# A change to a kernel

A Trainium2 kernel in raw Bass. Each change is traced through the code before it is run; then its result is given, and at the end why.

## The inputs

From the reference program:

~~~python
D_MODEL = 1024
BATCH = 1
SEQ = 2048
DEPTH = 2
DEC_BATCH = 8
DEC_SEQ = 1
PAST_LEN = 512
PAGE_SIZE = 128
N_A = DEPTH // 2
N_B = DEPTH - N_A
H_A = 4
DK_A = D_MODEL // 2 // H_A
DV_A = D_MODEL // H_A
DK_TOT = H_A * DK_A
DV_TOT = H_A * DV_A
GATE_RANK = 16
GATE_TAU = 16.0
GLA_CHUNK = 64
GLA_IN = 2 * DK_TOT + 2 * DV_TOT + GATE_RANK
HD_B = 64
H_B = D_MODEL // HD_B
D_B = H_B * HD_B
KV_OUT = 2 * D_B + H_B
Q_BLOCK = 128
EPS = 1e-6
kernel_name = "yoco_gla_fox_decoder_step"
_drawn_inputs = setup_inputs
def setup_inputs(seed: int = 0) -> dict:
    key = jax.random.key(seed)
    ks = jax.random.split(key, 32)
    f32 = jnp.float32
    n_pages = PAST_LEN // PAGE_SIZE
    used = DEC_BATCH * n_pages
    n_pool = used + (used + 3) // 4
    nrm = lambda k, shape, s: jax.random.normal(k, shape, f32) * s
    page_table = jax.random.permutation(ks[0], n_pool)[:used].reshape(DEC_BATCH, n_pages).astype(jnp.int32)
    return {
        "x_prompt": nrm(ks[1], (BATCH, SEQ, D_MODEL), 1.0),
        "x_sample": nrm(ks[2], (DEC_BATCH, DEC_SEQ, D_MODEL), 1.0),
        "c_prompt": nrm(ks[3], (BATCH, D_MODEL), 1.0),
        "c_sample": nrm(ks[4], (DEC_BATCH, D_MODEL), 1.0),
        "state_gla": nrm(ks[5], (N_A, DEC_BATCH, H_A, DK_A, DV_A), 1.0),
        "cache_k": nrm(ks[6], (n_pool, PAGE_SIZE, H_B, HD_B), 1.0),
        "cache_v": nrm(ks[7], (n_pool, PAGE_SIZE, H_B, HD_B), 1.0),
        "cache_logf": jax.nn.log_sigmoid(3.5 + nrm(ks[8], (n_pool, PAGE_SIZE, H_B), 1.5)),
        "page_table": page_table,
        "ada_w": nrm(ks[9], (DEPTH, D_MODEL, 3 * D_MODEL), 0.5 * D_MODEL ** -0.5),
        "ada_b": nrm(ks[10], (DEPTH, 3 * D_MODEL), 0.02),
        "gla_w_in": nrm(ks[11], (N_A, D_MODEL, GLA_IN), D_MODEL ** -0.5),
        "gla_w_g2": nrm(ks[12], (N_A, GATE_RANK, DK_TOT), GATE_RANK ** -0.5),
        "gla_b_g": nrm(ks[13], (N_A, DK_TOT), 0.1),
        "gla_onorm": 1.0 + nrm(ks[14], (N_A, DV_A), 0.02),
        "gla_w_out": nrm(ks[15], (N_A, DV_TOT, D_MODEL), DV_TOT ** -0.5),
        "kv_ada_w": nrm(ks[16], (D_MODEL, 2 * D_MODEL), 0.5 * D_MODEL ** -0.5),
        "kv_ada_b": nrm(ks[17], (2 * D_MODEL,), 0.02),
        "w_kv": nrm(ks[18], (D_MODEL, KV_OUT), D_MODEL ** -0.5),
        "b_f": jax.random.uniform(ks[19], (H_B,), f32, 1.0, 6.0),
        "k_norm": 1.0 + nrm(ks[20], (HD_B,), 0.02),
        "fox_w_in": nrm(ks[21], (N_B, D_MODEL, 2 * D_B), D_MODEL ** -0.5),
        "q_norm": 1.0 + nrm(ks[22], (N_B, HD_B), 0.02),
        "fox_w_out": nrm(ks[23], (N_B, D_B, D_MODEL), D_B ** -0.5),
    }
def setup_inputs(seed=0):
    import zlib
    import numpy as np
    out = dict(_drawn_inputs(seed))
    spreads = {}
    factors = {'cache_logf': 3.871, 'gla_onorm': 8.0, 'k_norm': 2.93, 'q_norm': 8.0}
    for name, (base, spread) in spreads.items():
        noise = np.random.default_rng([zlib.crc32(name.encode()), seed]).standard_normal(out[name].shape)
        drawn = base * np.exp(spread * noise) if base else spread * noise
        out[name] = __import__('jax').numpy.asarray(drawn.astype(out[name].dtype))
    for name, factor in factors.items():
        out[name] = (out[name] * factor).astype(out[name].dtype)
    return out
~~~

## The kernel

This version passes the check below. Parts that the changes do not touch are left out, as marked.

~~~python
from contextlib import ExitStack
import concourse.bass as bass
from concourse import mybir
P = 128
NB = 512
F32 = mybir.dt.float32
F32R = mybir.dt.float32r
BF16 = mybir.dt.bfloat16
I32 = mybir.dt.int32
ALU = mybir.AluOpType
ACT = mybir.ActivationFunctionType
AX = mybir.AxisListType
ds = bass.ds
# ... lines 14 to 22 left out
    g.ident = g.keep("ident", [P, P], F32)
    g.ident16 = g.keep("ident16", [P, P], BF16)
    g.eps = g.keep("eps", [P, 1], F32)
    g.one = g.keep("one", [P, 1], F32)
# ... lines 27 to 45 left out
def modulation_phase(nc, g):
    D, K, NC = g.D, g.K, g.NS + 1
# ... lines 48 to 55 left out
    with ExitStack() as st:
        sb = lambda n, s, d=F32: st.enter_context(nc.sbuf_tensor(n, s, d))
# ... lines 58 to 75 left out
        with nc.Block() as block:
            @block.sync
            def _(sp):
# ... lines 79 to 88 left out
                at = 0
# ... lines 90 to 207 left out
def projection_phase(nc, g, name, x_rows, x_sample, shift_block, scale_block, plan, loads=(), gate=None):
    D, K, T, NT, NS, NC = g.D, g.K, g.T, g.NT, g.NS, g.NS + 1
    HD = g.HD
    UB = NT + 1
    ROUNDS = NT // LINES
    NG = T // NB
# ... lines 214 to 220 left out
    with ExitStack() as st:
        sb = lambda n, s, d=F32: st.enter_context(nc.sbuf_tensor(f"{name}_{n}", s, d))
        sem = lambda n: g.sem(f"{name}_{n}")
# ... lines 224 to 357 left out
        with nc.Block() as block:
# ... lines 359 to 678 left out
            def _(pool):
# ... lines 680 to 695 left out
                pool.tensor_tensor(hs_lo[:, :, 0:NS], f_tile[0][:, 0:K * NS].rearrange("p (k c) -> p k c", c=NS),
                                   hs_hi[:, :, 0:NS].bitcast(F32), ALU.subtract).then_inc(lo_done, 1)
# ... lines 698 to 714 left out
def split_output_weight(act, dve, w_raw, w_hi, w_lo, w_loaded, hi_done, ready, K, row_scale=None, scaled=None):
# ... lines 716 to 722 left out
    if dve is not None:
        if row_scale is not None:
            dve.wait_ge(w_loaded, 16)
            for k in range(K):
                dve.tensor_scalar(w_raw[:, k, :], w_raw[:, k, :], row_scale[k], None, ALU.mult).then_inc(scaled, 1)
# ... lines 728 to 731 left out
def gla_phase(nc, g):
    D, K, NT, NS, HA, DV = g.D, g.K, g.NT, g.NS, g.HA, g.DV
    Q4, HALF = P // 4, P // 2
    NC = NS + 1
    with ExitStack() as st:
        sb = lambda n, s, d=F32: st.enter_context(nc.sbuf_tensor(f"gl_{n}", s, d))
        sem = lambda n: g.sem(f"gl_{n}")
# ... lines 739 to 752 left out
        S = sb("S", [P, HA, DV])
# ... lines 754 to 789 left out
        with nc.Block() as block:
            @block.sync
            def _(sp):
# ... lines 793 to 799 left out
                def load_sg(c):
                    sp.dma_start(sg[:, :], g.sg_gla[ds(c * P, P), :]).then_inc(sg_loaded, 16)
                def load_v(c):
                    sp.dma_start(v[:, :], g.v_gla[ds(c * P, P), :]).then_inc(v_loaded, 16)
                def store_x1(c):
                    sp.dma_start(g.x1[ds(c * P, P), :], y[:, :]).then_inc(x1_stored, 16)
                def step(c, first, last):
# ... lines 807 to 815 left out
                    sp.dma_start(x[:, :], g.i.x_prompt[0, ds(c * P, P), :]).then_inc(x_loaded, 16)
# ... lines 817 to 824 left out
                sp.dma_start(gate[:, :], g.mods[0:1, G0:G0 + D].broadcast_to([P, D])).then_inc(gate_loaded, 16)
# ... lines 826 to 833 left out
                def load_s(s):
# ... lines 835 to 838 left out
                    sp.dma_start(v_all[u], g.v_gla_s[s:s + 1, :].broadcast_to([P, HA * DV])).then_inc(v_all_loaded[u], 16)
# ... lines 840 to 853 left out
            def _(pe):
                def attend(c):
                    pe.wait_ge(att_in_ready, c + 1)
                    for hh in range(HA):
                        a = ps_att[:, hh * P:(hh + 1) * P]
                        pe.matmul(a, k_far[:, hh, :], q_far[:, hh, :], start=True, stop=False, skip_group_check=True)
                        for i in range(2):
                            lo = slice(2 * i * Q4, (2 * i + 1) * Q4)
                            hi = slice((2 * i + 1) * Q4, (2 * i + 2) * Q4)
# ... lines 863 to 933 left out
            def _(act):
# ... lines 935 to 952 left out
                def norm_scale(c, rows=P):
# ... lines 954 to 958 left out
                    act.activation(ln_ms[0:rows, :], stats[0:rows, :], ACT.Ln, scale=1.0 / DV,
                                   bias=g.eps[0:rows, :]).then_inc(stat_chain, 1)
# ... lines 961 to 987 left out
            def _(dve):
# ... lines 989 to 1015 left out
                def mask(c):
                    dve.wait_ge(att_full, c + 1)
                    dve.tensor_tensor(att[:, :, :], ps_att[:, :].rearrange("p (h c) -> p h c", c=P),
                                      g.keep_le[:, :].unsqueeze(1).broadcast_to([P, HA, P]), ALU.mult).then_inc(att_ready, 1)
# ... lines 1020 to 1033 left out
                def low(c):
                    for a in range(2):
                        dve.wait_ge(oT_hi_done, 2 * c + a + 1)
                        dve.tensor_tensor(oT_lo[:, 4 * a:4 * a + 4, :], ps_oT[a], oT_hi[:, 4 * a:4 * a + 4, :].bitcast(F32),
                                          ALU.subtract).then_inc(oT_lo_done, 1)
                def finish(c, x_tile, gate_tile, y_tile, rows=P):
# ... lines 1040 to 1046 left out
                    dve.tensor_tensor(y_tile[0:rows, :], y_tile[0:rows, :], x_tile[0:rows, :], ALU.add).then_inc(y_done, 1)
# ... lines 1048 to 1080 left out
                for s in range(NS):
# ... lines 1082 to 1087 left out
                    for hh in range(HA):
                        cols, at = slice(hh * DV, (hh + 1) * DV), hh * NS + s
# ... lines 1090 to 1092 left out
                    for hh in range(HA):
                        cols, at = slice(hh * DV, (hh + 1) * DV), hh * NS + s
# ... lines 1095 to 1100 left out
                dve.tensor_tensor(oT_lo[:, :, 0:NS], g.bank[4][:, 0:K * NS].rearrange("p (k c) -> p k c", c=NS),
                                  oT_hi[:, :, 0:NS].bitcast(F32), ALU.subtract).then_inc(oT_lo_done, 2)
# ... lines 1103 to 1115 left out
def fox_projections(nc, g):
    with ExitStack() as st:
# ... lines 1118 to 1121 left out
        projection_phase(nc, g, "fox", g.x1, g.x1_s, g.mod_fox, g.mod_fox + g.K, plan,
                         [(norm, g.i.q_norm[0:1, :].broadcast_to([P, g.HD]))])
def attention_phase(nc, g):
    T, NT, HD, HB, NG = g.T, g.NT, g.HD, g.HB, g.T // NB
    R = NB // P
    exp_units = [(G, i) for G in range(NG) for i in range(R * G + R)]
    UN = len(exp_units)
    units_to = lambda G: R * (G + 1) * (G + 2) // 2
    PAIRS = HB // 2
    PG = g.PAGES
# ... lines 1132 to 1140 stand in the diff
                  21: (NEXT, "turn", 2, 0), 23: (NEXT, "m_row", 0, 0), 25: (NEXT, "turn", 2, 1),
                  26: (OWN, "sum", 2, 0), 28: (OWN, "spread", 2, 0), 30: (NEXT, "m_row", 1, 0),
                  32: (NEXT, "turn", 3, 0), 35: (NEXT, "turn", 3, 1), UN: (NEXT, "m_row", 2, 0)}
    def slots_with(*whose):
        slots, n_turn = [[] for _ in range(UN + 1)], 0
        for e, (who, (kind, a, b)) in max_slots:
            if who in whose:
                slots[e].append((who, kind, a, b, e + AHEAD - (UN if who == NEXT else 0)))
                if e + 1 == len(max_slots) or (a, b) in ((R * G + R - 1, G) for G in range(NG)):
# ... lines 1150 to 1156 left out
    for f in [("turn", 0, 0), ("turn", 0, 1), ("turn", 1, 0)] + ahead[0:2] + [("turn", 1, 1)] + ahead[2:4] + \
            [("m_max", 0, 0), ("turn", 2, 0)] + ahead[4:6] + [("m_row", 0, 0)] + ahead[6:8] + [("turn", 2, 1)] + ahead[8:12] + \
            [("m_max", 1, 0), ("turn", 3, 0)] + ahead[12:15] + [("m_row", 1, 0)] + ahead[15:18] + [("turn", 3, 1)] + \
            ahead[18:24] + [("m_max", 2, 0), ("m_row", 2, 0)]:
        first_slots.append((OWN,) + f + ((n_max if f[0] == "max" else FIRST),))
        n_max += f[0] == "max"
        FIRST += f[0] in ("turn", "m_row")
    start_slots, AT_START = slots_with(OWN, NEXT)
    mid_slots, EACH = slots_with(LAST, OWN, NEXT)
    end_slots, _ = slots_with(LAST, OWN)
# ... lines 1167 to 1172 stand in the diff
        sem = lambda n: g.sem(f"at_{n}")
        rows = [sb(f"{n}_rows", [P, NT, P]) for n in "qk"]
# ... lines 1175 to 1181 stand in the diff
        p_sum = [sb(f"p_sum{s}", [P, 2, NB]) for s in range(2)]
# ... lines 1183 to 1189 stand in the diff
        table = sb("table", [1, g.NS * PG], I32)
        half = [slice(0, HD), slice(HD, P)]
        lf, F, in_tile = v[0][0:HB, :, :], v[1][0:HB, :, :], hi[1][1][0:HB, :].bitcast(F32).rearrange("p (t c) -> p t c", c=P)
        f_parts = hi[0][1][0:HB, :], lo[0][1][0:HB, :]
        totals, tile_ones = sb("totals", [HB, NT]), sb("tile_ones", [HB, NT])
        logf_turned, logf_kept, sums_made, sums_stored = sem("logf_turned"), sem("logf_kept"), sem("sums_made"), sem("sums_stored")
        sum_masks = sem("sum_masks")
# ... lines 1197 to 1202 stand in the diff
        st_full, p_ready, p_used, p_added = sem("st_full"), sem("p_ready"), sem("p_used"), sem("p_added")
        o_copied, spread_ready = sem("o_copied"), sem("spread_ready")
        o_stored = [sem(f"o_stored{s}") for s in range(2)]
        table_loaded, lf_loaded = sem("table_loaded"), sem("lf_loaded")
# ... lines 1207 to 1210 left out
        pair_of = lambda b: bank(b, 2).rearrange("p (a c) -> p a c", a=2)
        bank_st, bank_max, bank_o, bank_turn = (0, 2), 4, bank(6), bank(7)
# ... lines 1213 to 1238 left out
            with eng.Fori(0, PAIRS // 2 - 1) as j:
                step(j, 1)
                step(j + 1, 0)
            step(PAIRS // 2 - 1, 1)
# ... lines 1243 to 1251 stand in the diff
        with nc.Block() as block:
            @block.sync
            def _(sp):
                def load_rows(j, u):
                    for tile, src in zip(rows, (g.q_fox, g.k_rows)):
                        sp.dma_start(tile[:, :, :], src.rearrange("(t p) n -> p t n", p=P)[:, :, ds((2 * j + u) * P, P)])\
                            .then_inc(rows_loaded, 16)
                def load_v(j, u):
                    sp.dma_start(v[u][:, :, :], g.v_rows.rearrange("(t p) n -> p t n", p=P)
                                 [:, :, ds((2 * j + u) * P, P)]).then_inc(v_loaded[u], 16)
                def load_f(j, u):
# ... lines 1263 to 1268 stand in the diff
                def filler(j, u, base, kind, G, b, n):
                    if kind != "m_row":
                        return
                    sp.wait_ge(turn_used, base + n + 1 + 1)
                    for a in range(2):
                        for row, src in ((0, m_hi), (1, m_lo)):
                            at = a * HD + row
                            sp.dma_start(more[0][u][at:at + 1, G * NB:(G + 1) * NB].bitcast(F32)
                                         .rearrange("a (r c) -> a r c", c=P), src[a * R:(a + 1) * R, :].bitcast(F32))\
# ... lines 1278 to 1284 stand in the diff
                    sp.dma_start(g.lf_pages[:, w, ds((2 * j + u) * HB, HB)],
                                 g.i.cache_logf[ds(number, 1)].rearrange("a s h -> (a s) h")).then_inc(lf_loaded, 16)
                    sp.wait_ge(page_done, PG * (2 * j + u) + w + 1)
                    sp.dma_start(page[w % 2][:, :], g.i.cache_k[ds(number, 1)].rearrange("a s h d -> (a s) (h d)"))\
                        .then_inc(page_loaded[w % 2], 16)
                def step(j, u):
                    is_more = not is_last(j, u)
                    if is_more:
                        nxt = following(j, u)
                        sp.wait_ge(turn_full, before(j, u))
                        load_rows(*nxt)
                        sp.wait_ge(max_full, UN * (2 * j + u) + AHEAD + 1)
                        if is_first(j, u):
                            sp.wait_ge(cleared, len(clears))
                        load_f(*nxt)
                        load_v(*nxt)
# ... lines 1301 to 1306 stand in the diff
                            elif kind != "sum":
                                filler(*whose(who, j, u), before(j, u), kind, a, b, n)
                        if e in (page_at[1], page_at[3]):
                            load_page(j, u, 2 + (e == page_at[3]))
                        if is_more and e in (page_at[5], page_at[7]):
                            load_page(*nxt, (e == page_at[7]) * 1)
                sp.dma_start(table[:, :], g.i.page_table.rearrange("(a b) n -> a (b n)", a=1)).then_inc(table_loaded, 16)
                load_rows(0, 0)
                load_q_sample(0, 0)
                sp.wait_ge(sums_made, 5)
                load_v(0, 0)
# ... lines 1318 to 1324 stand in the diff
                    filler(0, 0, 0, kind, a, b, n)
                sp.wait_ge(table_loaded, 16)
                load_page(0, 0, 0)
                load_page(0, 0, 1)
                run_steps(sp, step)
                for who, kind, a, b, n in tail_slots:
                    if kind == "spread":
                        store_o(PAIRS // 2 - 1, 1, AFTER, a, n)
                sp.wait_ge(lf_loaded, 16 * g.NS * PG)
                for s in range(2):
                    sp.wait_ge(o_stored[s], 16 * (PAIRS * NG // 2 + 1))
            @block.tensor
            def _(pe):
# ... lines 1338 to 1341 left out
                def two_heads(bank_at, cols, left, right, l_cols, r_cols, first, last):
                    for a in range(2):
                        mm = pe.matmul(bank(bank_at + a)[:, cols], left[half[a], l_cols], right[half[a], r_cols],
                                       start=first, stop=last, skip_group_check=True)
                    return mm
                def turn(j, u, base, a, b, n, at=bank_turn, spare=0):
                    if (a, b) == (0, 0):
                        pe.wait_ge(rows_loaded, 32 * (2 * j + u) + 32)
                    pe.wait_ge(turn_used, base + n + 1 - spare)
                    for r in range(R):
                        mm = pe.transpose(at[:, r * P:(r + 1) * P], rows[b][:, R * a + r, :], g.ident[:, :])
# ... lines 1353 to 1368 stand in the diff
                    pe.matmul(at[0:2 * R, 0:P], m[:, :], g.ident[:, :], start=True, stop=True).then_inc(turn_full, 1)
                def sums(j, u, base, G, n):
                    pe.wait_ge(p_added, UN * (2 * j + u) + units_to(G) + PT)
                    pe.wait_ge(turn_used, base + n + 1)
                    for r in range(R):
                        for a in range(2):
                            mm = pe.matmul(bank_turn[:, 2 * r + a:2 * r + a + 1], p_sum[G % 2][:, a, r * P:(r + 1) * P], ones[:, :],
                                           start=True, stop=True)
                    mm.then_inc(turn_full, 1)
# ... lines 1378 to 1388 stand in the diff
                def logits(j, u, e):
                    G, i = exp_units[e]
                    skip = max(0, i - R * G) * P
                    keys, queries, cols = slice(i * P, (i + 1) * P), slice(G * NB + skip, (G + 1) * NB), slice(skip, NB)
                    b = bank_st[e % 2]
                    two_heads(b, cols, hi[1][u], hi[0][u], keys, queries, i < R * G, False)
                    two_heads(b, cols, hi[1][u], lo[0][u], keys, queries, False, False)
                    two_heads(b, cols, lo[1][u], hi[0][u], keys, queries, False, False)
                    two_heads(b, cols, more[1][u], more[0][u], keys, queries, False, True).then_inc(st_full, 1)
                def weigh_v(j, u, e):
# ... lines 1399 to 1404 left out
                    pe.wait_ge(p_ready, UN * h + e + 1 + 2)
# ... lines 1406 to 1419 left out
                def unit(j, u, e):
# ... lines 1421 to 1427 left out
                    for at, t, c, n in maxes:
                        if c == t // R:
                            max_wait(*at, t, c, n)
# ... lines 1431 to 1433 left out
                    for at, t, c, n in maxes:
                        if c != t // R:
                            max_wait(*at, t, c, n)
# ... lines 1437 to 1462 left out
                pe.wait_ge(max_done, AHEAD + 1)
                pe.wait_ge(turn_used, FIRST + 1)
# ... lines 1465 to 1468 left out
            def _(act):
                def filler(j, u, base, kind, a, b, n, at=bank_turn):
# ... lines 1471 to 1473 left out
                    act.activation(hi[b][u][:, a * NB:(a + 1) * NB], at, ACT.Copy).then_inc(turn_hi, 1)
                def exponential(j, u, e):
# ... lines 1476 to 1478 left out
                    act.wait_ge(st_full, UN * h + e + 1)
                    act.wait_ge(p_used, UN * h + e + 1)
                    act.wait_ge(p_added, UN * h + e + 1)
                    act.activation(p_tile[e % PT][:, :, skip:NB], pair_of(bank_st[e % 2])[:, :, skip:NB], ACT.Exp)\
                       .then_inc(p_ready, 1)
                def copy_o(j, u, G):
                    h = 2 * j + u
                    act.wait_ge(p_used, UN * h + units_to(G) + PT)
                    if G >= 2 or not is_first(j, u):
                        act.wait_ge(turn_used, use_done("spread", j, u, G - 2) + 1)
                    act.activation(o_raw[G % 2][:, :], bank_o, ACT.Copy).then_inc(o_copied, 1)
                def step(j, u):
                    for e in range(UN + 1):
                        if e < UN:
                            exponential(j, u, e)
                        for who, kind, a, b, n in slots_of(j, u)[e]:
                            filler(*whose(who, j, u), before(j, u), kind, a, b, n)
                        for G in range(NG):
                            if units_to(G) == e:
# ... lines 1498 to 1504 stand in the diff
            @block.vector
            def _(dve):
                def filler(j, u, base, kind, a, b, n, at=lambda n: bank_max, turn_at=lambda n: bank_turn):
                    h = 2 * j + u
                    if kind == "turn":
                        dve.wait_ge(turn_hi, 2 * NG * h + 2 * a + b + 1)
                        cols = slice(a * NB, (a + 1) * NB)
                        dve.tensor_tensor(lo[b][u][:, cols], turn_at(n), hi[b][u][:, cols].bitcast(F32), ALU.subtract)\
                           .then_inc(turn_used, 1)
                    if kind == "max":
                        t, c = a, b
                        w = min(NB, (t + 1) * P - c * NB)
# ... lines 1517 to 1524 stand in the diff
                        dve.tensor_reduce(m[:, :].rearrange("p (a r) -> p a r", a=2), chunk_max[:, :, :, 0:G + 1], AX.X, ALU.max)\
                           .then_inc(m_ready, 1)
                    if kind == "m_row":
# ... lines 1528 to 1531 left out
                        dve.tensor_scalar(m_hi[:, :], src, -1.0, None, ALU.mult).then_inc(m_chain, 1)
                        dve.wait_ge(m_chain, NG * h + G + 1)
                        dve.scalar_tensor_tensor(m_lo[:, :], src, -1.0, m_hi[:, :].bitcast(F32), ALU.mult, ALU.subtract)\
                           .then_inc(turn_used, 1)
                def score_page(j, u, n):
# ... lines 1537 to 1539 left out
                    if n % 2 == 0:
                        dve.wait_ge(page_loaded[w % 2], 32 * h + 16 * (w // 2) + 16)
                        dve.tensor_tensor(page[w % 2][:, :], page[w % 2][:, :], q_sample[u][:, :], ALU.mult).then_inc(page_prod, 1)
                    else:
                        dve.wait_ge(page_prod, PG * h + w + 1)
                        dve.tensor_reduce(g.scores[:, w, ds(h * HB, HB)], page[w % 2][:, :].rearrange("p (h d) -> p h d", d=HD),
                                          AX.X, ALU.add).then_inc(page_done, 1)
                def invert(j, u, base, G, n):
                    h, s = 2 * j + u, G % 2
# ... lines 1549 to 1562 stand in the diff
                    elif kind == "spread":
                        finish(j, u, base, a, n)
                    else:
                        filler(j, u, base, kind, a, b, n)
                def step(j, u):
                    for e in range(UN + 1):
# ... lines 1569 to 1572 left out
                def forget_sums():
# ... lines 1574 to 1580 left out
                    dve.tensor_tensor_scan(flat(F), flat(in_tile), flat(lf), 0.0, ALU.mult, ALU.add).then_inc(sums_made, 1)
# ... lines 1582 to 1585 left out
                    dve.tensor_tensor(F[:, 1:, :], F[:, 1:, :], totals[:, 0:NT - 1].unsqueeze(2).broadcast_to([HB, NT - 1, P]),
                                      ALU.add).then_inc(sums_made, 1)
                    dve.wait_ge(sums_made, 3)
                    dve.tensor_scalar(f_parts[0], flat(F), -1.0, None, ALU.mult).then_inc(sums_made, 1)
# ... lines 1590 to 1592 left out
                dve.sem_inc(turn_used, 1)
                dve.sem_inc(max_done, 1)
# ... lines 1595 to 1597 left out
                for s in range(2):
                    dve.sem_inc(o_stored[s], 16)
# ... lines 1600 to 1606 left out
            def _(pool):
# ... lines 1608 to 1615 left out
                def add(j, u, e):
# ... lines 1617 to 1623 left out
                    pool.wait_ge(p_ready, UN * h + e + 1 + 2)
                    if i == 0:
                        pool.tensor_tensor(p_sum[s][:, :, :], p_tile[e % PT][:, :, :],
                                           zero[:, :].unsqueeze(2).broadcast_to([P, 2, NB]), ALU.add).then_inc(p_added, 1)
                    elif i == 1 and G:
                        pool.tensor_tensor(p_sum[s][:, :, :], p_tile[(e - 1) % PT][:, :, :], p_tile[e % PT][:, :, :],
                                           ALU.add).then_inc(p_added, 2)
                    else:
                        pool.wait_ge(p_added, UN * h + e + PT)
                        pool.tensor_tensor(p_sum[s][:, :, skip:NB], p_sum[s][:, :, skip:NB], p_tile[e % PT][:, :, skip:NB],
                                           ALU.add).then_inc(p_added, 1)
# ... lines 1635 to 1638 left out
                pool.wait_ge(cleared, len(clears))
                run_steps(pool, step)
def sample_attention(nc, g):
    NS, HB, HD, D, PG = g.NS, g.HB, g.HD, g.D, g.PAGES
    S = PG * P
    STRIP = P // PG
    AHEAD = 5
    with ExitStack() as st:
        sb = lambda n, s, d=F32: st.enter_context(nc.sbuf_tensor(f"sa_{n}", s, d))
        sem = lambda n: g.sem(f"sa_{n}")
# ... lines 1649 to 1653 left out
        F, totals = sb("F", [P, PG, P]), sb("totals", [P, PG])
        in_page, ones = sb("in_page", [P, PG, P]), sb("ones", [P, PG])
# ... lines 1656 to 1662 left out
        v_loaded = [[sem(f"v_loaded{a}_{half}") for half in range(2)] for a in range(AHEAD)]
# ... lines 1664 to 1670 left out
        def load_pages(eng, b, half):
            if b >= AHEAD:
                eng.wait_ge(v_used, b - AHEAD + 1)
            for s in range(half * PG // 2, (half + 1) * PG // 2):
                number = eng.value_load(table[0:1, PG * b + s:PG * b + s + 1], min_val=0, max_val=g.POOL - 1)
                eng.dma_start(v_page[b % AHEAD][s][:, :], g.i.cache_v[ds(number, 1)].rearrange("a s h d -> (a s) (h d)"))\
                   .then_inc(v_loaded[b % AHEAD][half], 16)
        with nc.Block() as block:
# ... lines 1679 to 1697 left out
            def _(pool):
                pool.memset(in_page[:, :, :], 1.0).then_inc(masks, 1)
                pool.memset(ones[:, :], 1.0).then_inc(masks, 1)
# ... lines 1701 to 1711 left out
                for s in range(PG):
                    pool.wait_ge(pads, 3 + NS + s)
                    pool.affine_select(out=own_head[:, :].rearrange("p (h d) -> p h d", d=HD),
                                       in_=own_head[:, :].rearrange("p (h d) -> p h d", d=HD),
                                       compare_op=ALU.not_equal, fill=1.0, base=-STRIP * s,
                                       pattern=[[-1, HB], [0, HD]], channel_multiplier=1).then_inc(pads, 1)
# ... lines 1718 to 1720 left out
            def _(pe):
# ... lines 1722 to 1730 left out
                def weigh(b):
                    for half in range(2):
                        pe.wait_ge(v_loaded[b % AHEAD][half], 16 * PG // 2 * (b // AHEAD + 1))
# ... lines 1734 to 1757 left out
            def _(dve):
# ... lines 1759 to 1762 left out
                dve.tensor_tensor(q_row[:, :], q_row[:, :], k_row[:, :], ALU.mult).then_inc(chain, 1)
                dve.wait_ge(chain, 1)
                dve.tensor_reduce(logit[:, S:S + 1], q_row[:, :], AX.X, ALU.add).then_inc(chain, 1)
                dve.wait_ge(chain, 2)
                flat = lambda a: a[:, :, :].rearrange("p n c -> p (n c)")
                dve.tensor_tensor_scan(flat(F), flat(in_page), g.bank[0][:, 0:S], 0.0, ALU.mult, ALU.add).then_inc(chain, 1)
                dve.wait_ge(chain, 3)
                dve.tensor_tensor_scan(totals[:, :], ones[:, :], F[:, :, P - 1], 0.0, ALU.mult, ALU.add).then_inc(chain, 1)
                dve.wait_ge(chain, 4)
                dve.tensor_tensor(pages(logit), g.bank[1][:, 0:S].rearrange("p (n c) -> p n c", c=P), F[:, :, :],
                                  ALU.subtract).then_inc(chain, 1)
                dve.wait_ge(chain, 5)
                dve.tensor_tensor(pages(logit)[:, 1:, :], pages(logit)[:, 1:, :],
                                  totals[:, 0:PG - 1].unsqueeze(2).broadcast_to([P, PG - 1, P]), ALU.subtract).then_inc(chain, 1)
                dve.wait_ge(chain, 6)
                dve.tensor_tensor(lf_row[:, :], lf_row[:, :], totals[:, PG - 1:PG], ALU.add).then_inc(chain, 1)
                dve.wait_ge(chain, 7)
                dve.tensor_tensor(logit[:, S:S + 1], logit[:, S:S + 1], lf_row[:, :], ALU.subtract).then_inc(chain, 1)
                dve.wait_ge(chain, 8)
                dve.tensor_reduce(m[:, :], logit[:, :], AX.X, ALU.max).then_inc(chain, 1)
                dve.wait_ge(chain, 9)
                dve.tensor_scalar(logit[:, :], logit[:, :], m[:, :], None, ALU.subtract).then_inc(chain, 1)
# ... lines 1785 to 1788 left out
                dve.tensor_scalar(logit[:, :], logit[:, :], share[:, :], None, ALU.mult).then_inc(chain, 1)
# ... lines 1790 to 1795 left out
                dve.tensor_tensor(heads(v_new[:, :]), heads(v_new[:, :]),
                                  p_new[:, :].unsqueeze(2).broadcast_to([NS, HB, HD]), ALU.mult).then_inc(o_chain, 1)
# ... lines 1798 to 1807 left out
                for a in range(2):
                    cols = slice(a * NB, (a + 1) * NB)
                    dve.tensor_tensor(o[:, cols], v_new[:, cols], ps_o[a][0:NS, :], ALU.add).then_inc(o_chain, 1)
def output_phase(nc, g):
    D, K, NT, NS = g.D, g.K, g.NT, g.NS
    NG, R, UNITS = g.T // NB, NB // P, NT + 1
# ... lines 1814 to 1816 left out
    with ExitStack() as st:
        sb = lambda n, s, d=F32: st.enter_context(nc.sbuf_tensor(f"out_{n}", s, d))
        sem = lambda n: g.sem(f"out_{n}")
# ... lines 1820 to 1839 left out
        with nc.Block() as block:
            @block.sync
            def _(sp):
# ... lines 1843 to 1870 left out
                sp.dma_start(gate[:, :], g.mods[0:1, G0:G0 + D].broadcast_to([P, D])).then_inc(gates_loaded, 16)
# ... lines 1872 to 1933 left out
            def _(dve):
                def gate_o(n):
                    if n == SAMPLE:
                        dve.wait_ge(s_turned, 1)
                        dve.tensor_tensor(og_s[:, :], g.bank[0][:, 0:K * NS], sg_sT[:, :], ALU.mult).then_inc(og_ready, 1)
                    else:
                        u, cols = tile_cols(n)
                        dve.wait_ge(o_loaded[u], 32 * (tile_of(n) // R // 2) + 32)
                        dve.tensor_tensor(oT[u][:, :, cols], oT[u][:, :, cols], sgT[u][:, :, cols], ALU.mult).then_inc(og_ready, 1)
                def low(n):
# ... lines 1944 to 1946 left out
                    if n == SAMPLE:
                        dve.tensor_tensor(og_lo[n % 2][:, 0:K * NS], og_s[:, :], og_hi[n % 2][:, 0:K * NS].bitcast(F32),
                                          ALU.subtract).then_inc(lo_done, 1)
# ... lines 1950 to 1954 left out
                def finish(n):
# ... lines 1956 to 1966 left out
                    dve.tensor_tensor(y[u][0:rows, :], y[u][0:rows, :], x[u][0:rows, :], ALU.add).then_inc(y_done, 1)
                for k in range(K):
                    dve.wait_ge(w_hi_done, k + 1)
                    dve.tensor_tensor(w_lo[:, k, :], w_raw[:, k, :], w_hi[:, k, :].bitcast(F32), ALU.subtract).then_inc(w_ready, 1)
# ... lines 1971 to 1981 left out
def build(nc, inp, out):
    with ExitStack() as ctx:
# ... lines 1984 to 1987 left out
        def sem(name):
            sems.append(nc.alloc_semaphore(name))
            return sems[-1]
        g.sem = sem
# ... lines 1992 to 1998 left out
        g.T, g.D = inp.x_prompt.shape[1:]
# ... lines 2000 to 2002 left out
        g.POOL, g.PAGE, g.HB, g.HD = inp.cache_k.shape
# ... lines 2004 to 2007 left out
        T, D, NS, K = g.T, g.D, g.NS, g.K
        dram = lambda n, s: nc.dram_tensor(n, s, F32, kind="Internal").ap()
# ... lines 2010 to 2014 left out
        g.logf_all = g.keep("logf_all", [P, g.NT * g.HB], F32)
        g.logf_s = g.keep("logf_s", [NS, g.HB], F32)
        QK = g.HA * g.DK
        g.qT, g.kT, g.bT = dram("qT", (QK, T)), dram("kT", (QK, T)), dram("bT", (QK, T))
        g.v_gla, g.sg_gla = dram("v_gla", (T, g.HA * g.DV)), dram("sg_gla", (T, g.HA * g.DV))
        c = g.HA * NS
        g.qT_s, g.kT_s, g.aT_s = dram("qT_s", (P, c)), dram("kT_s", (P, c)), dram("aT_s", (P, c))
# ... lines 2022 to 2028 stand in the diff
        run(make_constants)
        run(modulation_phase)
        run(gla_projections)
        run(gla_phase)
# ... lines 2033 to 2040 left out
def kernel(x_prompt, x_sample, c_prompt, c_sample, state_gla, cache_k, cache_v, cache_logf, page_table, ada_w,
# ... lines 2042 to 2048 left out
    def load(name, a):
        arrays[f"in_{name}"] = a = np.ascontiguousarray(a)
        return nc.dram_tensor(f"in_{name}", a.shape, mybir.dt.from_np(a.dtype), kind="ExternalInput").ap()
    def store(name, shape):
        shapes[name] = shape
        return nc.dram_tensor(f"out_{name}", shape, F32, kind="ExternalOutput").ap()
# ... lines 2055 to 2095 left out
~~~

## The check

Each version is built for the chip and then run in the instruction-level simulator with its race detector on. The run must end, and the outputs must be finite and agree with the reference within bounds. A version can fail by a data race, a semaphore race, a deadlock, NaN or inf, wrong values, a read of memory that it has not written, or a refusal by the build. The simulator fills memory that was never written with NaN and refuses most reads of bytes that still belong to an earlier tile. The race detector takes semaphore waits and drains, with what follows from them, as order. Queue order serves between TensorE's matmuls and transposes, except in the row-tile case below; on another engine it does not order a compute instruction's write after an earlier compute instruction's read, whatever the distance. It also counts as data races, when nothing orders them, two engines on one PSUM bank and 32-partition quadrant, reads included; two matmuls from different row tiles of one tiling mode into one bank and quadrant; and two Pool instructions in which different Q7 cores both read or both write the same 16 partitions, the cores being counted from each operand's start partition. A wait on an engine's compute instruction covers its earlier compute instructions. Most reads of SBUF or PSUM bytes last written under another tensor's name are refused, padding included.

## Change 1, to the kernel above

~~~diff
--- before.py
+++ after.py
@@ -1132,9 +1132,10 @@
     assert PG == 4 and PAIRS == g.NS and PAIRS % 2 == 0
     OWN, NEXT, LAST = 0, 1, 2
     maxima_of = lambda G: [("max", t, c) for t in range(R * G, R * G + R) for c in range(G + 1)]
+    last_maxima = [("max", t, c) for c in range(NG) for t in range(T // P - R, T // P)]
     ahead = [f for G in range(NG - 1) for f in maxima_of(G)]
     AHEAD = len(ahead)
-    max_slots = list(enumerate([(OWN, f) for f in maxima_of(NG - 1)] + [(NEXT, f) for f in ahead]))
+    max_slots = list(enumerate([(OWN, f) for f in last_maxima] + [(NEXT, f) for f in ahead]))
     turn_slots = {2: (LAST, "sum", 3, 0), 4: (LAST, "spread", 3, 0), 6: (OWN, "sum", 0, 0), 8: (OWN, "spread", 0, 0),
                   9: (NEXT, "turn", 0, 0), 11: (NEXT, "turn", 0, 1), 13: (NEXT, "turn", 1, 0), 14: (OWN, "sum", 1, 0),
                   16: (OWN, "spread", 1, 0), 17: (OWN, "m_row", 3, 0), 18: (NEXT, "turn", 1, 1),
@@ -1167,6 +1168,7 @@
     tail_slots = [(LAST,) + f[1:4] + (n,) for n, f in enumerate(f for f in turn_slots.values() if f[0] == LAST)]
     AT_END = sum(f[1] in ("sum", "spread", "m_row") for slot in end_slots for f in slot)
     page_at = (1, 5, 10, 15, 20, 27, 33, 38)
+    f_slots = (R, 2 * R, 3 * R, 4 * R)
     PT = 5
     with ExitStack() as st:
         sb = lambda n, s, d=F32: st.enter_context(nc.sbuf_tensor(f"at_{n}", s, d))
@@ -1175,7 +1177,8 @@
         hi = [[sb(f"{n}T_hi{u}", [P, T], F32R) for u in range(2)] for n in "qk"]
         lo = [[sb(f"{n}T_lo{u}", [P, T], F32R) for u in range(2)] for n in "qk"]
         more = [[sb(f"{n}_more{u}", [P, T], F32R) for u in range(2)] for n in "qk"]
-        pick_f = sb("pick_f", [P, P], F32R)
+        f_wide = sb("f_wide", [P, 2, T])
+        max_seen = sb("max_seen", [P, UN])
         ones, zero = sb("ones", [P, 1]), sb("zero", [P, 1])
         v = [sb(f"v{u}", [P, NT, P]) for u in range(2)]
         p_tile = [sb(f"p{s}", [P, 2, NB]) for s in range(PT)]
@@ -1183,7 +1186,8 @@
         chunk_max = sb("chunk_max", [P, 2, R, NG])
         m = sb("m", [P, 2 * R])
         m_hi, m_lo = sb("m_hi", [2 * R, P], F32R), sb("m_lo", [2 * R, P], F32R)
-        o_raw, spread, o = ([sb(f"{n}{s}", [P, NB]) for s in range(2)] for n in ("o_raw", "spread", "o"))
+        o_raw = [sb(f"o_raw{s}", [P, NB]) for s in range(2)]
+        spread, o = sb("spread", [P, NB]), sb("o", [P, NB])
         share = [sb(f"share{s}", [P, 2 * R]) for s in range(2)]
         q_sample = [sb(f"q_sample{u}", [P, g.D]) for u in range(2)]
         page = [sb(f"page{w}", [P, g.D]) for w in range(2)]
@@ -1197,6 +1201,8 @@
         cleared = sem("cleared")
         rows_loaded, f_loaded = sem("rows_loaded"), sem("f_loaded")
         v_loaded = [sem(f"v_loaded{u}") for u in range(2)]
+        f_wide_loaded = [sem(f"f_wide_loaded{c}") for c in range(NG)]
+        max_chain = sem("max_chain")
         turn_full, turn_hi, turn_used = sem("turn_full"), sem("turn_hi"), sem("turn_used")
         max_full, max_done, m_ready, m_chain = sem("max_full"), sem("max_done"), sem("m_ready"), sem("m_chain")
         m_stored = sem("m_stored")
@@ -1243,9 +1249,7 @@
         def more_clears(u):
             return [(more[b][u][:, :].bitcast(F32), 0.0) for b in range(2)] + \
                    [(more[b][u][rows_, :].bitcast(F32), 1.0) for b in range(2) for rows_ in (slice(0, 4), slice(HD, HD + 4))]
-        clears = [(ones[:, :], 1.0), (zero[:, :], 0.0), (pick_f[:, :].bitcast(F32), 0.0)]
-        clears += [(pick_f[at:at + 4, :].bitcast(F32), 1.0) for at in (0, HD)]
-        clears += [(pick_f[at:at + 2, :].bitcast(F32), 0.0) for at in (0, HD)]
+        clears = [(ones[:, :], 1.0), (zero[:, :], 0.0)]
         clears += more_clears(0)
         CLEARED = len(clears)
         clears += more_clears(1)
@@ -1263,6 +1267,10 @@
                     for a in range(2):
                         sp.dma_start(more[1][u][a * HD + 2:a * HD + 4, :].bitcast(F32),
                                      g.f_both[ds(4 * (2 * j + u) + 2 * a, 2), :]).then_inc(f_loaded, 16)
+                def load_f_wide(j, u, c):
+                    sp.dma_start(f_wide[:, :, c * NB:(c + 1) * NB],
+                                 g.F[ds(2 * (2 * j + u), 2), c * NB:(c + 1) * NB].rearrange("(o a) t -> o a t", o=1)
+                                 .broadcast_to([P, 2, NB])).then_inc(f_wide_loaded[c], 16)
                 def load_q_sample(j, u):
                     sp.dma_start(q_sample[u][:, :], g.q_fox_s[ds(2 * j + u, 1), :].broadcast_to([P, g.D]))\
                         .then_inc(q_sample_loaded[u], 16)
@@ -1278,7 +1286,7 @@
                                 .then_inc(m_stored, 16)
                 def store_o(j, u, base, G, n):
                     sp.wait_ge(turn_used, base + n + 1 + 1)
-                    sp.dma_start(g.o_foxT[ds((2 * j + u) * P, P), G * NB:(G + 1) * NB], o[G % 2][:, :])\
+                    sp.dma_start(g.o_foxT[ds((2 * j + u) * P, P), G * NB:(G + 1) * NB], o[:, :])\
                       .then_inc(o_stored[G % 2], 16)
                 def load_page(j, u, w):
                     number = sp.value_load(table[0:1, ds(PG * (2 * j + u) + w, 1)], min_val=0, max_val=g.POOL - 1)
@@ -1301,6 +1309,9 @@
                         sp.wait_ge(page_done, PG * (2 * j + u) + 2)
                         load_q_sample(*nxt)
                     for e in range(UN + 1):
+                        if is_more and e in f_slots:
+                            sp.wait_ge(max_done, UN * (2 * j + u) + AHEAD + R * f_slots.index(e) + R + 1)
+                            load_f_wide(*nxt, f_slots.index(e))
                         for who, kind, a, b, n in slots_of(j, u)[e]:
                             if kind == "spread":
                                 store_o(*whose(who, j, u), before(j, u), a, n)
@@ -1318,7 +1329,10 @@
                 both = g.f_both.rearrange("(h a) t -> h a t", a=2)
                 for a, part in enumerate(f_parts):
                     sp.dma_start(both[:, a, :], part.bitcast(F32)).then_inc(sums_stored, 16)
-                sp.wait_ge(sums_stored, 32)
+                sp.dma_start(g.F, F.rearrange("p t c -> p (t c)")).then_inc(sums_stored, 16)
+                sp.wait_ge(sums_stored, 48)
+                for c in range(NG):
+                    load_f_wide(0, 0, c)
                 sp.wait_ge(cleared, CLEARED)
                 load_f(0, 0)
                 for who, kind, a, b, n in first_slots:
@@ -1353,16 +1367,14 @@
                     mm.then_inc(turn_full, 1)
                 def max_wait(j, u, t, c, n, spare=0):
                     h = 2 * j + u
-                    if (t, c) == (0, 0):
-                        pe.wait_ge(f_loaded, 32 * h + 32)
                     if t % R == 0 and c == 0:
                         pe.wait_ge(turn_hi, 2 * NG * h + 2 * (t // R) + 2)
                     pe.wait_ge(max_done, UN * h + n + 1 - spare)
                 def maxima(j, u, t, c, at=bank_max):
                     w = min(NB, (t + 1) * P - c * NB)
                     keys, diagonal = slice(c * NB, c * NB + w), c == t // R
-                    two_heads(at, slice(0, w), hi[0][u], hi[1][u], slice(t * P, (t + 1) * P), keys, not diagonal, False)
-                    two_heads(at, slice(0, w), pick_f, more[1][u], slice(0, P), keys, False, True).then_inc(max_full, 1)
+                    two_heads(at, slice(0, w), hi[0][u], hi[1][u], slice(t * P, (t + 1) * P), keys, not diagonal, True)\
+                        .then_inc(max_full, 1)
                 def m_row(j, u, base, G, n, at=bank_turn, spare=0):
                     pe.wait_ge(m_ready, NG * (2 * j + u) + G + 1 + 1)
                     pe.wait_ge(turn_used, base + n + 1 - spare)
@@ -1378,11 +1390,13 @@
                 def spread_out(j, u, base, G, n):
                     pe.wait_ge(spread_ready, NG * (2 * j + u) + G + 1)
                     for r in range(R):
-                        mm = pe.transpose(bank_turn[:, r * P:(r + 1) * P], spread[G % 2][:, r * P:(r + 1) * P], g.ident[:, :])
+                        mm = pe.transpose(bank_turn[:, r * P:(r + 1) * P], spread[:, r * P:(r + 1) * P], g.ident[:, :])
                     mm.then_inc(turn_full, 1)
                 def logits_wait(j, u, e):
                     h = 2 * j + u
                     G, i = exp_units[e]
+                    if e == 0:
+                        pe.wait_ge(f_loaded, 32 * h + 32)
                     if i == 0:
                         pe.wait_ge(m_stored, 64 * (NG * h + G) + 64 + 64)
                     pe.wait_ge(p_ready, UN * h + e + 1)
@@ -1498,7 +1512,7 @@
                                 copy_o(j, u, G)
                 act.sem_inc(p_ready, 2)
                 act.sem_inc(o_copied, 1)
-                act.wait_ge(sums_stored, 32)
+                act.wait_ge(sums_stored, 48)
                 for who, kind, a, b, n in first_slots:
                     filler(0, 0, 0, kind, a, b, n, first_turn(n))
                 run_steps(act, step)
@@ -1517,8 +1531,12 @@
                         if t % R == 0 and c == 0:
                             dve.wait_ge(m_ready, NG * h + t // R + 1)
                         dve.wait_ge(max_full, UN * h + n + 1)
-                        dve.tensor_reduce(chunk_max[:, :, t % R, c], pair_of(at(n))[:, :, 0:w], AX.X, ALU.max)\
-                           .then_inc(max_done, 1)
+                        dve.wait_ge(f_wide_loaded[c], 16 * h + 16)
+                        dve.tensor_copy(max_seen[:, n:n + 1], g.one[:, :])
+                        for a in range(2):
+                            op = dve.tensor_tensor_reduce(pair_of(at(n))[:, a, 0:w], pair_of(at(n))[:, a, 0:w], f_wide[:, a, c * NB:c * NB + w],
+                                                          1.0, -3.0e38, ALU.subtract, ALU.max, chunk_max[:, a, t % R, c:c + 1])
+                        op.then_inc(max_done, 1)
                     if kind == "m_max":
                         G = a
                         dve.wait_ge(max_done, UN * h + units_to(G) + 1)
@@ -1549,14 +1567,14 @@
                     dve.wait_ge(turn_full, base + n + 1)
                     dve.reciprocal(share[s][:, :], bank_turn[:, 0:2 * R]).then_inc(turn_used, 1)
                     dve.wait_ge(turn_used, base + n + 1 + 1)
-                    dve.tensor_copy(spread[s][:, :].rearrange("p (r d) -> p r d", d=HD),
+                    dve.tensor_copy(spread[:, :].rearrange("p (r d) -> p r d", d=HD),
                                     share[s][:, :].unsqueeze(2).broadcast_to([P, 2 * R, HD])).then_inc(spread_ready, 1)
                 def finish(j, u, base, G, n):
                     h, s = 2 * j + u, G % 2
                     dve.wait_ge(turn_full, base + n + 1)
                     dve.wait_ge(o_copied, NG * h + G + 1 + 1)
-                    dve.wait_ge(o_stored[s], 16 * (NG // 2 * h + G // 2) + 16)
-                    dve.tensor_tensor(o[s][:, :], o_raw[s][:, :], bank_turn, ALU.mult).then_inc(turn_used, 1)
+                    dve.wait_ge(o_stored[1 - s], 16 * (NG // 2 * h + (G + 1) // 2) + 16)
+                    dve.tensor_tensor(o[:, :], o_raw[s][:, :], bank_turn, ALU.mult).then_inc(turn_used, 1)
                 def turn_op(j, u, base, kind, a, b, n):
                     if kind == "sum":
                         invert(j, u, base, a, n)
@@ -2022,7 +2040,7 @@
         g.v_gla_s, g.sg_gla_s = dram("v_gla_s", (NS, g.HA * g.DV)), dram("sg_gla_s", (NS, g.HA * g.DV))
         g.x1, g.x1_s = dram("x1", (T, D)), dram("x1_s", (NS, D))
         g.q_fox, g.sg_foxT, g.o_foxT = dram("q_fox", (T, D)), dram("sg_foxT", (D, T)), dram("o_foxT", (D, T))
-        g.f_both = dram("f_both", (2 * g.HB, T))
+        g.f_both, g.F = dram("f_both", (2 * g.HB, T)), dram("F", (g.HB, T))
         g.k_rows, g.v_rows = (a[0].rearrange("t h d -> t (h d)") for a in (out.k_prompt, out.v_prompt))
         g.o_fox_s = dram("o_fox_s", (NS, D))
         g.q_fox_s, g.sg_fox_sT = dram("q_fox_s", (NS, D)), dram("sg_fox_sT", (P, K * NS))
~~~

### Trace

1. Hunks in order.
 - `last_maxima` reorders the last group's maxima c-major, indexed by `n`.
 - `f_slots = (4, 8, 12, 16)`.
 - `pick_f` goes; `f_wide` [P,2,T] and `max_seen` [P,UN] come; `spread` and `o` become single.
 - New semaphores are `f_wide_loaded[0..3]` and `max_chain`.
 - `clears` shrinks.
 - SP gets `load_f_wide`, a new `store_o` source, a slot wait on `max_done`, a store to `g.F`, and a count of 48.
 - PE moves the `f_loaded` wait, drops the `pick_f` matmul, and reads the single `spread`.
 - ACT waits for 48.
 - DVE uses `tensor_tensor_reduce` on the maxima banks; `finish` waits on `o_stored[1 - s]`.
 - DRAM gains `F` (16, 2048).

2. Numbers: NT=16, R=4, NG=4, UN=4+8+12+16=40, AHEAD=4+8+12=24, PAIRS=8. `last_maxima` has 16 entries: (12,0)..(15,0), (12,1)..(15,1), and so on to (15,3). 24+16=40, so the total is unchanged. Does the `m_max` trigger move? It fires on (15,3), which is still e=15, with n=24+15=39. The triggers on (3,0), (7,1), (11,2) stand in the untouched `ahead`. `t % R == 0 and c == 0` holds at (12,0), which is first, so the `turn_hi` and `m_ready` waits precede all 16. The `m_max` wait `units_to(3) + 1` = 41 still means all maxima of the step. Closed.

3. Values: the old code added rows 2 and 3 of `more[1][u]`, made from `f_parts` = -F. The new code computes PSUM minus F. `load_f_wide` takes rows 2h and 2h+1; `f_both` rows 4h+2a belong to head 2h+a, so index a matches `half[a]`. In `maxima`, stop is now True on the only matmul pair; `not diagonal` keeps start False on diagonals as before, where the opening matmul is in the left-out lines 1431 to 1433. For non-diagonals start=True clears the bits. Any small change in m cancels, because the same `m_hi`/`m_lo` enters the exponent and the sum.

4. `tensor_tensor_reduce`: out and in0 are the same PSUM slice, fp32; in1 is in SBUF. One tensor input comes from PSUM, which respects the Trainium skill's PSUM page (at most one PSUM tensor input, 4-byte writes). The accumulator goes to `chunk_max[:, a, t % R, c:c+1]`, [P,1], max from -3.0e38 over 1.0*in0 - in1. w is 512 off the diagonal and 128 to 512 on it, equal on all operands. Both SBUF operands start at partition 0. The builder's argument order for this op cannot be confirmed from the printed lines.

5. Is the in-place PSUM write a hazard? PE fills the banks, DVE waits `max_full` h*40+n+1, and the two ops touch banks 4 and 5 separately. The second increments `max_done`; a wait on it covers the first. PE's next maximum waits `max_done` UN*h+n+1 (initial increment 1), so n finished maxima. In the prologue other banks with `spare` are used under the same rule, and `pe.wait_ge(max_done, AHEAD + 1)` precedes the logits. Closed for the printed lines.

6. `max_seen[:, n:n+1]` is written from `g.one` and never read. Column n is written again one step later; between them DVE waits `max_full`, which PE raises after waiting on `max_done`, whose DVE increment covers the earlier copy. No race. `max_chain` is idle.

7. `f_wide` overwrite. In step h at e=4 SP waits `max_done` 40h+24+0+4+1 = 40h+29: with the initial 1, that is 28 maxima, n=0..27, all c=0 readers of h. At e=8: 40h+33, n through 31, all c=1. At e=12: c=2. At e=16: 40h+41, all of c=3. Reads by NEXT begin at e=16 with (0,0) and wait `f_wide_loaded[0]` 16(h+1)+16. Before c-major order this guard would not have held; now it does. Initial load gives 16, satisfying h=0. Each semaphore has one DMA in flight, since the next depends on DVE having passed the previous wait. The last step has no `is_more`, so nothing is left over.

8. Does SP's new wait close a cycle? At slot e it needs DVE maxima of slots below e only (e=4 needs e≤3; e=16 needs e≤15). DVE's needs from SP at slots ≤15 include the `f_wide` loads, stores at 4 and 8 and pages at 5, 10 and 15, issued at or before their use. `m_row` stores come from SP at 17, 23, 30, 40; logits of group 3 are at unit 24, after 17. The slot 40 store serves the next step's group 2 at unit 12, and SP issues it before the next step's slots. No cycle.

9. `g.F` store: SP has passed `sums_made` 5, and F is final by 3 (the source sits in v[1]). SP waits 48 = 3×16 before reading `g.F` and before any later overwrite of v[1] by `load_v`. `load_v(0, 0)` writes v[0] only. ACT waits 48 too; a wait of 32 could be met by the wrong pair, and both printed waits were raised. DVE's writes to `lo[0][1]` follow ACT's `turn_hi`.

10. Moved `f_loaded` wait: the only readers of `more[1]` are now the logits, and `logits_wait` at e=0 waits 32h+32. That function also carries the `m_stored` wait. The prologue call of `max_wait` is in left-out lines 1437 to 1462. Load h+1 is issued after `max_full` 40h+25, the first maximum of step h, which PE issues after the logits of h-1, the readers of that buffer. `load_f(0,0)` follows `cleared` ≥ CLEARED = 2+6 = 8, and the u=1 load follows all clears, 14. `ones` is first read by `sums` at slot 6, after the e=0 logits. The Pool loop over `clears` is left out.

11. Single `o`: `finish` G=0 waits `o_stored[1]` 32h+16, which is all 2h odd stores plus the initial 16. G=1 waits `o_stored[0]` 16(2h+1)+16, store 0. G=2 waits `o_stored[1]` 16(2h+1)+16, store 1. G=3 waits `o_stored[0]` 16(2h+2)+16, store 2. Always the preceding store, and older ones follow through the earlier `finish`. The final wait is 16*17 on each. Stores sit at slots 4, 8, 16, 28, each before the next `finish`. Closed.

12. Single `spread`: `invert` G writes it at 6, 14, 26, next 2; its reader `spread_out` runs at 8, 16, 28, next 4. `invert` waits `turn_full` for its own sum, later on PE than the previous transposes. Closed.

13. Space, bytes per partition. rows 16384, hi 32768, lo 32768, more 32768, f_wide 16384, max_seen 160, ones and zero 8, v 16384, p 20480, p_sum 8192, chunk_max 128, m 32, m_hi and m_lo 1024, o_raw 4096, spread and o 4096, share 64, q_sample 8192, page 8192, table 128, totals and tile_ones 128: total 202376. The limit is about 208 KiB, which leaves about 10,400 for kept tensors. Those inferable come to about 6.5 KB (`logf_all` 1024, `scores` and `lf_pages` 2048 each, ident 512, ident16 256, `keep_le` 512). The modulation columns and other masks are left out, so the sum cannot be finished. It is near the limit; halving `o` and `spread` buys back 4096.

14. Weighing: no ordering fault is found. The riskiest new access is the reload of `f_wide` under the maxima, closed by `sp.wait_ge(max_done, UN * (2 * j + u) + AHEAD + R * f_slots.index(e) + R + 1)` with the c-major order. Residual risk is a build refusal on space or on the new op. The forecast is a pass.

Verdict before the run: it passes the check (chance of passing: 77 in 100).

### Result

The version passed the check. It also gave the right result on a Trainium2 chip.

## Why change 1 passed

A near version failed with a data race:

~~~text
RaceCondition: Single-core race (core 0)
WRITE(at_max_zero) without proper synchronization with prior op WRITE(at_max_zero) which is DVE instruction #1771, but this WRITE is only synchronized with DVE instructions through #1768.
Prior Instruction I-17215 : DVE TensorCopy wait:S[at_f_wide_loaded0]>=16 out=[dt.float32@at_max_zero_set:[[1, 128], [1, 1]]] in=[dt.float32@eps_set:[[1, 128], [1, 1]]] 
Current Instruction I-17220 : DVE TensorCopy wait:S[at_f_wide_loaded0]>=16 out=[dt.float32@at_max_zero_set:[[1, 128], [1, 1]]] in=[dt.float32@eps_set:[[1, 128], [1, 1]]] 
~~~

From that version to this one:

~~~diff
--- before.py
+++ after.py
@@ -1179,5 +1179,5 @@
         more = [[sb(f"{n}_more{u}", [P, T], F32R) for u in range(2)] for n in "qk"]
         f_wide = sb("f_wide", [P, 2, T])
-        max_zero = sb("max_zero", [P, 1])
+        max_seen = sb("max_seen", [P, UN])
         ones, zero = sb("ones", [P, 1]), sb("zero", [P, 1])
         v = [sb(f"v{u}", [P, NT, P]) for u in range(2)]
@@ -1533,8 +1533,8 @@
                         dve.wait_ge(max_full, UN * h + n + 1)
                         dve.wait_ge(f_wide_loaded[c], 16 * h + 16)
-                        dve.tensor_copy(max_zero[:, :], g.eps[:, :])
+                        dve.tensor_copy(max_seen[:, n:n + 1], g.one[:, :])
                         for a in range(2):
                             op = dve.tensor_tensor_reduce(pair_of(at(n))[:, a, 0:w], pair_of(at(n))[:, a, 0:w], f_wide[:, a, c * NB:c * NB + w],
-                                                          1.0, -3.0e38, ALU.add, ALU.max, chunk_max[:, a, t % R, c:c + 1])
+                                                          1.0, -3.0e38, ALU.subtract, ALU.max, chunk_max[:, a, t % R, c:c + 1])
                         op.then_inc(max_done, 1)
                     if kind == "m_max":
~~~

The easiest place to break is the small DVE write added before each maximum. In the near version every maximum copied into the same `max_zero[:, :]`. The message names two such TensorCopy writes, with DVE ordered only through #1768 while the earlier copy is #1771. `dve.wait_ge(max_full, UN * h + n + 1)` covers the earlier copy only if PE waited for the preceding maximum. `pe.wait_ge(max_done, UN * h + n + 1 - spare)` relaxes that wait in the prologue, which likely explains the pair, since the prologue's `spare` values are not printed. By the message, DVE queue order does not order two writes.

Here `max_seen[:, n:n + 1]` gives each of the 40 maxima its own column. Column n returns only in the next step. There PE, with `spare` 0, waits for `max_done` 40(h+1)+n+1 before raising the `max_full` that DVE awaits, so the earlier copy is covered.

The other reuse, `f_wide`, is held by `sp.wait_ge(max_done, UN * (2 * j + u) + AHEAD + R * f_slots.index(e) + R + 1)`. With `last_maxima` c-major, 40h+29 covers n=0..27, the last readers of chunk 0 in step h. `g.F` is read after `sums_stored` 48, all three stores.

The trace in hindsight. The forecast was right. Step 6 decided it: column n returns a step later, behind `max_full` and `max_done`. It did not mention the relaxed prologue waits; distinct columns cover those.

Step 8 is false in "pages at 5, 10 and 15": `score_page` waits for a page only at even `n`, that is at `page_at[0]`, `page_at[2]`, `page_at[4]` and `page_at[6]`, slots 1, 10, 20 and 33, so only 1 and 10 lie at or below 15. The missing cycle stands.

The rest recounts, including 202376 bytes and about 10,400 left. Steps 3, 5, 9, 10 and 13 touched left-out lines. The result settles the argument order of `tensor_tensor_reduce` and the space for the kept tensors.

To carry over. When a change adds a small scratch write before each item on VectorE, check that a wait covers the previous write to the same bytes, above all in a prologue whose waits are relaxed by a `spare`. Separate columns remove the need within one round, and the next round still needs a covering wait.
